# A change to a kernel

A Trainium2 kernel in Tile for eight cores. Each change is traced through the code before it is run; then its result is given, and at the end why.

## The inputs

From the reference program:

~~~python
D_MODEL = 1024
BATCH = 1
SEQ = 1024
DEPTH = 1
HEAD_DIM = 64
Q_BLOCK = 128
EPS = 1e-6
A_HEADS = 8
A_W = A_HEADS * HEAD_DIM
B_HEADS = 8
B_W = B_HEADS * HEAD_DIM
B_Q_RANK = 256
B_KV_RANK = 128
IDX_HEADS = 8
IDX_DIM = 32
IDX_TOPK_MAX = 256
C_GROUPS = ((128, 1), (512, 4), (2048, 16))
C_HEADS_PER_GROUP = 4
C_HEADS = C_HEADS_PER_GROUP * len(C_GROUPS)
C_W = C_HEADS * HEAD_DIM
IN_WIDTHS = (A_W, A_W, A_W, A_HEADS, A_W,
             B_Q_RANK, B_KV_RANK, IDX_DIM, IDX_HEADS, B_W,
             C_W, C_W, C_W, C_W,
             D_MODEL, D_MODEL, D_MODEL)
D_IN = sum(IN_WIDTHS)
kernel_name = "hybrid_fox_dsa_dilated_gated"
F32 = jnp.float32
_drawn_inputs = setup_float32
def setup_float32(seed: int = 0) -> dict:
    key = jax.random.key(0)
    ks = jax.random.split(key, 16)
    nrm = lambda k, shape, fan_in: jax.random.normal(k, shape, F32) * (fan_in ** -0.5)
    return {
        "x": jax.random.normal(ks[0], (BATCH, SEQ, D_MODEL), F32),
        "norm_g": 1.0 + 0.05 * jax.random.normal(ks[1], (DEPTH, D_MODEL), F32),
        "w_in": nrm(ks[2], (DEPTH, D_MODEL, D_IN), D_MODEL),
        "b_forget": 1.0 + 0.5 * jax.random.normal(ks[3], (DEPTH, A_HEADS), F32),
        "g_cq": 1.0 + 0.05 * jax.random.normal(ks[4], (DEPTH, B_Q_RANK), F32),
        "w_uq": nrm(ks[5], (DEPTH, B_Q_RANK, B_W), B_Q_RANK),
        "w_uq_idx": nrm(ks[6], (DEPTH, B_Q_RANK, IDX_HEADS * IDX_DIM), B_Q_RANK),
        "g_ckv": 1.0 + 0.05 * jax.random.normal(ks[7], (DEPTH, B_KV_RANK), F32),
        "w_ukv": nrm(ks[8], (DEPTH, B_KV_RANK, 2 * HEAD_DIM), B_KV_RANK),
        "w_a": nrm(ks[9], (DEPTH, A_W, D_MODEL), A_W),
        "w_b": nrm(ks[10], (DEPTH, B_W, D_MODEL), B_W),
        "w_c": nrm(ks[11], (DEPTH, C_W, D_MODEL), C_W),
        "w_o": nrm(ks[12], (DEPTH, D_MODEL, D_MODEL), D_MODEL),
        "final_g": 1.0 + 0.05 * jax.random.normal(ks[13], (D_MODEL,), F32),
    }
def setup_float32(seed=0):
    import zlib
    import numpy as np
    out = dict(_drawn_inputs(seed))
    spreads = {}
    factors = {'g_ckv': 6.884}
    for name, (base, spread) in spreads.items():
        noise = np.random.default_rng([zlib.crc32(name.encode()), seed]).standard_normal(out[name].shape)
        drawn = base * np.exp(spread * noise) if base else spread * noise
        out[name] = __import__('jax').numpy.asarray(drawn.astype(out[name].dtype))
    for name, factor in factors.items():
        out[name] = (out[name] * factor).astype(out[name].dtype)
    return out
def setup_inputs():
    return {k: jnp.asarray(v).astype(jnp.bfloat16) for k, v in setup_float32(0).items()}
~~~

## The kernel

This version passes the check below. Parts that the changes do not touch are left out, as marked.

~~~python
import numpy as np
import ml_dtypes
from concourse import mybir
import concourse.bass as bass
from contextlib import ExitStack
from concourse.kernels.custom_comms.mesh import tile_mesh_allgather_device
# ... lines 7 to 12 stand in the diff
NEG = -1e30
EPS = 1e-6
G = [list(range(8))]
WIDTHS = (512, 512, 512, 8, 512, 256, 128, 32, 8, 512, 768, 768, 768, 768, 1024, 1024, 1024)
OFF = [0] + np.cumsum(WIDTHS).tolist()
(QA, KA, VA, FA, ZA, CQ, CKV, KIDX, WIDX, ZB, QC, KC, VC, ZC, GA, GB, GC, _) = OFF
def input_shard_spec():
    return {"x": (None, ("core_a", "core_b", "hbm"), None)}
def _tables():
    q = np.arange(128)[:, None]
    slopes = np.exp2(-8.0 * (np.arange(12) + 1.0) / 12)
    diag = np.where(np.arange(128)[None, :] <= q, 0.0, NEG)
    ct = np.zeros((8, 128, 1152))
    dist = 128 + q - np.arange(256)[None, :]
    band = (dist >= 0) & (dist <= 128)
    j = np.arange(128)
    same = (j[:, None] % 2) == (j[None, :] % 2)
    dd = (j[:, None] - j[None, :]) // 2
    for r in range(8):
        t, p = r // 2, r % 2
        first = band & ((np.arange(256)[None, :] >= 128) | (p == 1))
        ct[r, :, 0:256] = np.where(first, -slopes[t] * dist, NEG)
        ct[r, :, 256:512] = np.where(band, -slopes[t] * dist, NEG)
        for qo in range(2):
            for k_o in range(2):
                d1 = 2 * (j[:, None] - j[None, :]) + qo - k_o
                o = 512 + 256 * qo + 128 * k_o
                ct[r, :, o:o + 128] = np.where((d1 >= 0) & (d1 <= 128), -slopes[4 + t] * 4.0 * d1, NEG)
        ct[r, :, 1024:1152] = np.where(same & (dd >= 0), -slopes[8 + t] * 16.0 * dd, NEG)
    cm = np.zeros((8, 128, 1024))
    for r in range(8):
        cm[r] = np.where(np.arange(1024)[None, :] <= 128 * r + q, 0.0, NEG)
    kaug = np.zeros((33, 1024))
    pos = np.arange(1024)
    kaug[0] = (pos // 8) * 8
    kaug[32] = pos % 8
    qaug = np.zeros((33, 8, 128))
    for h in range(8):
        qaug[0, h] = qaug[32, h] = 2.0 ** -(h + 1)
    u8 = np.triu(np.ones((8, 8)), 1)
    b = lambda a: np.ascontiguousarray(a).astype(ml_dtypes.bfloat16)
    f = lambda a: np.ascontiguousarray(a).astype(np.float32)
    return dict(ident=b(np.eye(128)), identf=f(np.eye(128)), diag=b(diag), ct=f(ct), cm=b(cm),
                kaug=b(kaug), qaug=b(qaug.reshape(33, 1024)), u8=f(u8))
def kernel(tc, ins, outs):
    nc = tc.nc
    T = {k: nc.inline_tensor(v, name="tab_" + k) for k, v in _tables().items()}
    x = ins["x"][0]
    w_in = ins["w_in"][0].rearrange("(t p) d -> p t d", p=128)
    out = outs[0]
    pid = nc.sync.partition_id()
    ppid = nc.tensor.partition_id()
    par = ppid % 2
    spar = pid % 2
    th = pid // 2
    with tc.sbuf_pool(name="sb", bufs=1) as sb, \
            tc.sbuf_pool(name="wk", bufs=2) as wk, \
            tc.psum_pool(name="big", bufs=2) as big, \
# ... lines 71 to 77 stand in the diff
                flip[0] ^= 1
                eng = "a" if flip[0] else "v"
            if eng == "a":
                return nc.scalar.copy(o, i)
            return nc.vector.tensor_copy(o, i)
        def bigt():
            return big.tile([128, 1024], F32, name="bigt")
        def smt():
            return smp.tile([128, 512], F32, name="smt")
        def tpt():
            return tpp.tile([128, 8, 128], BF, name="tpt")
        def lgt():
            return wk.tile([128, 1024], F32, name="lg", bufs=3)
        def Pt():
            return wk.tile([128, 1024], BF, name="P", bufs=3)
        def ptt():
            return wk.tile([128, 8, 128], BF, name="pt", bufs=3)
        def weave(*specs):
            live = [[g, n] for g, n in specs]
            while live:
                for e in list(live):
                    for _ in range(e[1]):
                        if next(e[0], "end") == "end":
                            live.remove(e)
                            break
        def run(g):
            for _ in g:
                pass
        nc.scalar.preload_act_table_set("natural_log_exp_and_others")
        hT = sb.tile([128, 1024, 8], BF, name="hT", tag="hT")
        kvg = sb.tile([128, 8, 256], BF, name="kvg")
# ... lines 109 to 112 left out
        cc = es.enter_context(tc.collective(replica_groups=G, shared_outs=[hT[:], kvg[:], gr[:], yar[:], ycr[:]], sems=5))
        sems = list(cc.sems)
        def send(dst, src, whole, ns, **pat):
            sem = sems.pop(0)
            inc = cc.remote_dma_broadcast_einops(dst, src, remote_sem=sem, **pat)
            cc.wait_inc(sem, inc, acquire=[whole[:]], expected_ns=ns)
        xo = sb.tile([128, 1024], BF, name="xo")
        nc.sync.dma_start(out=xo[:], in_=x)
        ident = sb.tile([128, 128], BF, name="ident")
        nc.scalar.dma_start(out=ident[:], in_=T["ident"][:, :])
        gbc = sb.tile([128, 1024], BF, name="gbc", tag="fgb")
        nc.sync.dma_start(out=gbc[:], in_=ins["norm_g"][0].partition_broadcast(128))
        w424 = sb.tile([128, 8, 512], BF, name="w424", tag="w424")
        nc.sync.dma_start(out=w424[:, :, 0:424], in_=w_in[:, :, CQ:ZB])
        cqbc = sb.tile([128, 256], BF, name="cqbc")
        nc.scalar.dma_start(out=cqbc[:], in_=ins["g_cq"][0].partition_broadcast(128))
        ckvbc = sb.tile([128, 128], BF, name="ckvbc")
        nc.scalar.dma_start(out=ckvbc[:], in_=ins["g_ckv"][0].partition_broadcast(128))
# ... lines 131 to 175 stand in the diff
        for e in range(2):
# ... lines 177 to 233 stand in the diff
        nc.sync.dma_start(out=kTb[64:97, :], in_=T["kaug"][:, :])
        yc = sb.tile([128, 8, 102], F32, name="yc")
        nc.gpsimd.memset(yc[:], 0.0)
        c12 = dr.tile([1024, 68], F32, name="c12")
        nc.sync.dma_start(out=c12[:, :].rearrange("(s p) f -> p s f", p=128), in_=yc[:, :, 0:68])
        wa = sb.tile([128, 4, 1024], BF, name="wa", tag="w424")
        nc.sync.dma_start(out=wa[:], in_=ins["w_a"][0].rearrange("(t p) d -> p t d", p=128))
        wc = sb.tile([128, 6, 1024], BF, name="wc")
        nc.sync.dma_start(out=wc[:], in_=ins["w_c"][0].rearrange("(t p) d -> p t d", p=128))
# ... lines 243 to 246 left out
        def aqk_gen():
            for c in range(2):
                ps = smt()
                for k in range(8):
                    nc.tensor.matmul(ps[:], w1[:, k, 0:128], hT[:, 512 * c:512 * c + 512, k], start=(k == 0), stop=(k == 7))
                    if k == 3:
                        yield
                nc.scalar.mul(qTA[0:64, c * 512:(c + 1) * 512], ps[0:64, :], 0.125)
# ... lines 255 to 263 stand in the diff
        t = tpt()
        for i in range(4):
# ... lines 266 to 291 stand in the diff
        fr = sb.tile([128, 8], F32, name="fr")
        def va_gen():
            for r0, n in ((0, 3), (3, 3), (6, 2)):
                ps = smt()
                psv = ps[:, 0:129 * n].rearrange("p (a d) -> p a d", a=n)
                for a in range(n):
                    for k in range(8):
# ... lines 299 to 319 stand in the diff
                nc.tensor.matmul(b[0:64, c * 512:(c + 1) * 512], wukv[:, 0:64], kvg[:, 4 * c:4 * c + 4, 0:128], start=True, stop=True)
            copy(kTb[0:64, :], b[0:64, :], "a")
            ps = smt()
            psv = ps[:].rearrange("p (k d) -> p k d", k=8)
            for k in range(8):
                nc.tensor.matmul(psv[:, k, :], kvg[:, k, 0:128], wukv[:, 64:128], start=True, stop=True)
            copy(vb[:, :, 0:64], psv, "a")
            yield
            ps = smt()
            psv = ps[:].rearrange("p (i q) -> p i q", i=4)
            for i in range(4):
                for k in range(2):
                    nc.tensor.matmul(psv[:, i, :], wuq[:, k, i * 128:(i + 1) * 128], cqT[:, k, :], start=(k == 0), stop=(k == 1))
            qv = qTb[:].rearrange("p (i e) q -> p i e q", e=2)
            nc.scalar.mul(qv[0:64, :, 0, :], psv[0:64, :, :], 0.125)
            nc.scalar.mul(qv[0:64, :, 1, :], psv[64:128, :, :], 0.125)
            yield
        vb = sb.tile([128, 8, 65], BF, name="vb")
        nc.gpsimd.memset(vb[:, :, 64:65], 1.0)
        def forget_gen():
            lf = sb.tile([128, 8], F32, name="lf")
            f1 = sb.tile([128, 8], F32, name="f1")
            nc.vector.tensor_scalar(fr[:], fr[:], bfg[:], None, A.add)
            nc.scalar.activation(f1[:], fr[:], F.Abs)
            nc.scalar.activation(f1[:], f1[:], F.Exp, scale=-1.0)
            nc.scalar.activation(f1[:], f1[:], F.Ln, bias=onet[:])
            nc.vector.scalar_tensor_tensor(lf[:], fr[:], 0.0, f1[:], A.min, A.subtract)
            yield
# ... lines 348 to 352 left out
            nc.vector.tensor_tensor_scan(cs[:], lft[:], lft[:], 0.0, A.add, A.bypass)
            yield
# ... lines 355 to 358 left out
            nc.vector.tensor_scalar(cs[:], cs[:], base[:], -1.0, A.add, A.mult)
            ch = sb.tile([8, 2, 128], BF, name="ch")
            nc.vector.tensor_copy(ch[:, 0, :], cs[:])
            nc.vector.tensor_tensor(ch[:, 1, :], cs[:], ch[:, 0, :], A.subtract)
            nc.gpsimd.dma_start(out=kTA[64:65, :].rearrange("a (b q) -> a b q", b=8), in_=ch[:, 0, :])
            nc.gpsimd.dma_start(out=kTA[96:97, :].rearrange("a (b q) -> a b q", b=8), in_=ch[:, 1, :])
            yield
        gz = sb.tile([128, 8, 608], BF, name="gz")
        def gate_gen():
            for rr in range(8):
                ps = smt()
                for k in range(8):
# ... lines 371 to 378 stand in the diff
                nc.scalar.activation(gz[:, rr, 224:608], ps[:, 0:384], F.Tanh, scale=0.5)
                yield
# ... lines 381 to 404 stand in the diff
            u = sb.tile([128, 1], F32, name="u")
            ju = sb.tile([128, 1024], U16, name="ju")
            nc.vector.memset(cand[:], 32768.0)
            for bit in range(15, -1, -1):
                v = float(1 << bit)
                nc.vector.tensor_scalar(ju[:], sq[:], cand[:], 0.0, A.is_ge, A.add, accum_out=cnt[:])
# ... lines 411 to 418 stand in the diff
        kT0 = sb.tile([64, 640], BF, name="kT0")
        qT1 = sb.tile([64, 512], BF, name="qT1")
        kT1 = sb.tile([64, 512], BF, name="kT1")
        qT2 = sb.tile([64, 512], BF, name="qT2")
        kT2 = sb.tile([64, 512], BF, name="kT2")
        v12 = sb.tile([128, 4, 130], BF, name="v12")
        for c in (64, 129):
            nc.gpsimd.memset(v12[:, :, c:c + 1], 1.0)
        h2 = hT[:].rearrange("p (i m b) k -> p k b m i", m=4, b=2)
        def cproj_gen():
            prev = 896 - par * 512
            ps = smt()
# ... lines 431 to 437 stand in the diff
                nc.tensor.matmul(ps[0:64, 0:128], w1[:, k, 192:256], hT[:, bass.ds(prev, 128), k], start=(k == 0), stop=(k == 7))
            copy(kT0[:, 0:128], ps[0:64, 0:128], "a")
            yield
            for c0, qT, kT in ((256, qT1, kT1), (384, qT2, kT2)):
                ps = smt()
# ... lines 443 to 449 stand in the diff
                psv = ps[:, 0:256].rearrange("p (a d) -> p a d", a=2)
                for a in range(2):
                    for k in range(8):
                        nc.tensor.matmul(psv[:, a, :], h2[:, k, bass.ds(par, 1), a0 + a, :], w1[:, k, 641:769], start=(k == 0), stop=(k == 7))
                copy(v12[:, a0:a0 + 2, :].rearrange("p a (g d) -> p a g d", g=2)[:, :, :, 0:64], psv.rearrange("p a (g d) -> p a g d", g=2), "a")
                yield
        def trans(P, nb, eng):
            t = tpt()
            for i in range(nb):
                nc.tensor.transpose(t[:, i, :], P[:, i * 128:(i + 1) * 128], ident[:])
            pt = ptt()
            copy(pt[:, 0:nb, :], t[:, 0:nb, :], eng)
            return pt
        ya = sb.tile([128, 8, 64], BF, name="ya")
        def aatt_gen():
            rc = sb.tile([128, 8], F32, name="rc")
            nmA = sb.tile([128, 8], F32, name="nmA")
            st = {}
            def second(i):
                st["t", i] = trans(st.pop(i), i + 1, "a" if i % 2 else "v")
            def third(i):
                pt = st.pop(("t", i))
                pv = smt() if i % 4 == 0 else st["pv"]
                st["pv"] = pv
                for kb in range(i + 1):
                    nc.tensor.matmul(pv[:, (i % 4) * 128:(i % 4) * 128 + 65], pt[:, kb, :], vA[:, kb, :], start=(kb == 0), stop=(kb == i))
                if i % 4 == 3:
                    pvv = pv[:].rearrange("p (b d) -> p b d", b=4)
                    i0 = i - 3
                    nc.vector.reciprocal(rc[:, i0:i0 + 4], pvv[:, :, 64])
                    nc.vector.tensor_tensor(ya[:, i0:i0 + 4, :], pvv[:, :, 0:64], rc[:, i0:i0 + 4].unsqueeze(2).broadcast_to([128, 4, 64]), A.mult)
            for i in range(8):
                W = (i + 1) * 128
                b = bigt()
                for c in range(0, W, 512):
                    e = min(W, c + 512)
                    last = e == W
                    nc.tensor.matmul(b[:, c:e], qTA[:, i * 128:(i + 1) * 128], kTA[:, c:e], start=True, stop=not last)
                    if last:
                        nc.tensor.matmul(b[:, W - 128:W], ident[:], diag[:], start=False, stop=True)
                nc.vector.tensor_reduce(nmA[:, i:i + 1], b[:, 0:W], X, A.max, negate=True)
                P = Pt()
                nc.scalar.activation(P[:, 0:W], b[:, 0:W], F.Exp, bias=nmA[:, i:i + 1])
                st[i] = P
                yield
                if i:
                    second(i - 1)
                if i > 1:
                    third(i - 2)
            yield
            second(7)
            third(6)
            yield
            third(7)
            send(yar[:], ya[:], yar, 3000, rearrange="R P S F -> S P R F")
        def catt_gen():
# ... lines 506 to 511 left out
            for i in range(4):
                vb0 = [v0[:, bass.ds(prevb if i == 0 else par * 4 + (i - 1), 1), :], v0[:, bass.ds(par * 4 + i, 1), :]]
                jobs.append((qT0[:, i * 128:(i + 1) * 128], kT0[:, i * 128:i * 128 + 256], 256, 0 if i == 0 else 256, vb0))
# ... lines 515 to 520 left out
            def first(g):
                b = bigt()
                P = Pt()
                lg = lgt()
# ... lines 525 to 531 left out
                for n in range(4):
# ... lines 533 to 535 left out
                    nc.vector.tensor_tensor_reduce(out=lg[:, o:o + W], in0=b[:, o:o + W], in1=ctab[:, tb:tb + W], op0=A.add, op1=A.min, scale=-1.0, scalar=3e38, accum_out=nm[:, c:c + 1])
                    nc.scalar.activation(P[:, o:o + W], lg[:, o:o + W], F.Exp, bias=nm[:, c:c + 1], scale=-1.0)
                return P, pos
            def second(g, P, pos):
                t = tpt()
                s = 0
                for n in range(4):
                    W = jobs[4 * g + n][2]
                    for a in range(W // 128):
                        nc.tensor.transpose(t[:, s, :], P[:, pos[n] + a * 128:pos[n] + (a + 1) * 128], ident[:])
                        s += 1
                pt = ptt()
                copy(pt[:, 0:s, :], t[:, 0:s, :], "a")
# ... lines 549 to 562 left out
            for n, g in enumerate((1, 2, 0)):
                st[g] = first(g)
                yield
                if n:
                    gp = (1, 2, 0)[n - 1]
                    second(gp, *st[gp])
                    if gp == 2:
                        nc.sync.dma_start(out=cv[bass.ds(spar, 1)].rearrange("a i t f -> (a i) t f"), in_=co[:].rearrange("p t g f -> p t (g f)"))
                        nc.sync.dma_start(out=yc[:, :, 34:102], in_=c12[:, :].rearrange("(s p) f -> p s f", p=128))
            yield
            second(0, *st[0])
            nc.sync.dma_start(out=yc[:, bass.ds(spar * 4, 4), 0:34], in_=co0[:])
            send(ycr[:], yc[:], ycr, 4000, rearrange="R P S F -> S P R F")
            yield
        yzb = sb.tile([128, 512], BF, name="yzb")
        ybn = sb.tile([128, 8, 64], BF, name="ybn")
        def batt_gen():
            nmB = sb.tile([128, 8], F32, name="nmB")
            rcB = sb.tile([128, 8], F32, name="rcB")
            st = {}
            def second(h):
                st["t", h] = trans(st.pop(h), 8, "a" if h % 4 else "v")
            def third(h):
                pt = st.pop(("t", h))
                pv = smt() if h % 4 == 0 else st["pv"]
                st["pv"] = pv
                for kb in range(8):
                    nc.tensor.matmul(pv[:, (h % 4) * 128:(h % 4) * 128 + 65], pt[:, kb, :], vb[:, kb, :], start=(kb == 0), stop=(kb == 7))
                if h % 4 == 3:
                    pvv = pv[:].rearrange("p (b d) -> p b d", b=4)
                    h0 = h - 3
                    nc.vector.reciprocal(rcB[:, h0:h0 + 4], pvv[:, :, 64])
                    nc.vector.tensor_tensor(ybn[:, h0:h0 + 4, :], pvv[:, :, 0:64], rcB[:, h0:h0 + 4].unsqueeze(2).broadcast_to([128, 4, 64]), A.mult)
            for h in range(8):
                b = bigt()
                for c in range(2):
                    nc.tensor.matmul(b[:, c * 512:(c + 1) * 512], qTb[:, h, :], kTb[:, c * 512:(c + 1) * 512], start=True, stop=True)
                lg = lgt()
                nc.vector.tensor_tensor_reduce(out=lg[:], in0=b[:], in1=mb[:], op0=A.add, op1=A.min, scale=-1.0, scalar=3e38, accum_out=nmB[:, h:h + 1])
                P = Pt()
                nc.scalar.activation(P[:], lg[:], F.Exp, bias=nmB[:, h:h + 1], scale=-1.0)
                st[h] = P
                yield
                if h:
                    second(h - 1)
                if h > 1:
                    third(h - 2)
            yield
            second(7)
            third(6)
            yield
            third(7)
        yT = sb.tile([128, 14, 128], BF, name="yT")
        macc = sb.tile([128, 1024], F32, name="macc", tag="acc")
        gv = lambda c: gr[:, :, 224 + 128 * c:352 + 128 * c]
        v8 = lambda ap: ap.rearrange("p (a d) -> p a d", a=8)
        def branch(yz, c0, n, wt):
            t = tpt()
            for i in range(n):
                nc.tensor.transpose(t[:, i, :], yz[:, i * 128:(i + 1) * 128], ident[:])
            copy(yT[:, c0:c0 + n, :], t[:, 0:n, :])
            b = bigt()
# ... lines 625 to 630 left out
        def abranch():
            nc.vector.tensor_tensor(yza[:].rearrange("p (s d) -> p s d", s=8), yar[:], gr[:, :, 0:64], A.mult)
            return branch(yza, 0, 4, wa)
        def cbranch():
            fv = ycr[:].rearrange("p (t e) (g f) -> p e g t f", e=2, g=3)
            md = sb.tile([128, 2, 12], F32, name="md")
            for v in range(2):
                nc.vector.tensor_tensor(md[:, v, :].rearrange("p (g t) -> p g t", g=3), fv[:, 0, :, :, 32 + v], fv[:, 1, :, :, 32 + v], A.add)
            ov = ycr[:].rearrange("p (t e) (g f) -> p g e t f", e=2, g=3)
            oc = sb.tile([128, 12, 64], BF, name="oc")
            for g in range(3):
                nc.vector.tensor_tensor(oc[:, 4 * g:4 * g + 4, :], ov[:, g, 0, :, 0:32].bitcast(BF), ov[:, g, 1, :, 0:32].bitcast(BF), A.add)
            nmx = sb.tile([128, 4], F32, name="nmx")
            mgt = md[:, 1, :].rearrange("p (g t) -> p t g", g=3)
            nc.vector.tensor_reduce(nmx[:], mgt, X, A.min)
            ee = sb.tile([128, 12], F32, name="ee")
            eg = ee[:].rearrange("p (g t) -> p g t", g=3)
            nc.vector.tensor_tensor(eg, nmx[:].unsqueeze(1).broadcast_to([128, 3, 4]), md[:, 1, :].rearrange("p (g t) -> p g t", g=3), A.subtract)
            nc.scalar.activation(ee[:], ee[:], F.Exp)
            dd = sb.tile([128, 12], F32, name="dd")
            nc.vector.tensor_tensor(dd[:], ee[:], md[:, 0, :], A.mult)
            ssum = sb.tile([128, 4], F32, name="ssum")
            nc.vector.tensor_reduce(ssum[:], dd[:].rearrange("p (g t) -> p t g", g=3), X, A.add)
            nc.vector.reciprocal(ssum[:], ssum[:])
            nc.vector.tensor_tensor(eg, eg, ssum[:].unsqueeze(1).broadcast_to([128, 3, 4]), A.mult)
            gc_ = lgt()
            nc.vector.tensor_tensor(gc_[:, 0:768].rearrange("p (h d) -> p h d", h=12), oc[:], ee[:].unsqueeze(2).broadcast_to([128, 12, 64]), A.mult)
            nc.vector.tensor_tensor(yzc[:].rearrange("p (r d) -> p r d", r=8), gc_[:, 0:768].rearrange("p (r d) -> p r d", r=8), gr[:, :, 128:224], A.mult)
            b = branch(yzc, 8, 6, wc)
            mt = lgt()
            nc.vector.scalar_tensor_tensor(v8(mt[:]), gv(2), 1.0, v8(b[:]), A.add, A.mult)
            nc.vector.tensor_tensor(macc[:], macc[:], mt[:], A.add)
        gg = gate_gen()
# ... lines 664 to 690 stand in the diff
        cbranch()
        b = abranch()
        mg = sb.tile([128, 1024], BF, name="mg", tag="lo")
        mT = sb.tile([128, 8, 128], BF, name="mT")
        mt = lgt()
        for e in range(2):
            h5 = slice(512 * e, 512 * e + 512)
            v4 = lambda ap: ap.rearrange("p (a d) -> p a d", a=4)
            nc.vector.scalar_tensor_tensor(v4(mt[:, h5]), gv(0)[:, 4 * e:4 * e + 4, :], 1.0, v4(b[:, h5]), A.add, A.mult)
            nc.vector.tensor_tensor(mg[:, h5], macc[:, h5], mt[:, h5], A.add)
            t = tpt()
            for k in range(4):
                nc.tensor.transpose(t[:, k, :], mg[:, (4 * e + k) * 128:(4 * e + k + 1) * 128], ident[:])
            copy(mT[:, 4 * e:4 * e + 4, :], t[:, 0:4, :], "a")
        b = bigt()
# ... lines 706 to 709 left out
        yo = lgt()
        yg = lgt()
        of = sb.tile([128, 1024], BF, name="of", tag="hi")
        junk = wk.tile([128, 1024], BF, name="junk", bufs=1)
        ssf = sb.tile([128, 2], F32, name="ssf")
        rsf = sb.tile([128, 1], F32, name="rsf")
        for e in range(2):
            h5 = slice(512 * e, 512 * e + 512)
            nc.vector.scalar_tensor_tensor(yo[:, h5], b[:, h5], 0.25, xo[:, h5], A.mult, A.add)
            nc.scalar.activation(junk[:, h5], yo[:, h5], F.Square, accum_out=ssf[:, e:e + 1])
            nc.vector.tensor_tensor(yg[:, h5], yo[:, h5], fgb[:, h5], A.mult)
        nc.vector.tensor_tensor(rsf[:], ssf[:, 0:1], ssf[:, 1:2], A.add)
        nc.scalar.activation(rsf[:], rsf[:], F.Ln, bias=epst[:], scale=1.0 / 1024)
        nc.scalar.activation(rsf[:], rsf[:], F.Exp, scale=-0.5)
        nc.vector.tensor_scalar(of[:, 0:512], yg[:, 0:512], rsf[:], None, A.mult)
        nc.scalar.mul(of[:, 512:1024], yg[:, 512:1024], rsf[:])
        es.close()
        og = sb.tile([128, 8, 1024], BF, name="og", tag="w1")
        tile_mesh_allgather_device(tc, og[:], of[:], "R p f -> S p R f", replica_groups=G)
        nc.sync.dma_start(out=out[0].rearrange("(r p) d -> p r d", p=128), in_=og[:])
~~~

## The check

Each version is built for the chip and then run in the instruction-level simulator with its race detector on. The run must end, and the outputs must be finite and agree with the reference within bounds. A version can fail by a data race, a semaphore race, a deadlock, NaN or inf, wrong values, a read of memory that it has not written, or a refusal by the build. The simulator fills memory that was never written with NaN and refuses most reads of bytes that still belong to an earlier tile. Tile gives a tile its slot at its first write; tiles of one tag take their slots in the order in which the code first writes them, while other ready work may be reordered; a deadlock over slots is found when the kernel is built.

## Change 1, to the kernel above

~~~diff
--- before.py
+++ after.py
@@ -7,6 +7,7 @@
 BF = mybir.dt.bfloat16
 F32 = mybir.dt.float32
 U16 = mybir.dt.uint16
+H16 = mybir.dt.float16
 A = mybir.AluOpType
 F = mybir.ActivationFunctionType
 X = mybir.AxisListType.X
@@ -71,7 +72,7 @@
             tc.psum_pool(name="tp", bufs=2) as tpp, \
             tc.psum_pool(name="sm", bufs=2) as smp, \
             tc.tile_pool(name="dr", bufs=1, space=bass.MemoryType.DRAM) as dr, \
-            tc.manual_schedule(engines={mybir.EngineType.PE, mybir.EngineType.SP}):
+            tc.manual_schedule(engines={mybir.EngineType.PE, mybir.EngineType.SP, mybir.EngineType.Activation, mybir.EngineType.DVE}):
         flip = [0]
         def copy(o, i, eng=None):
             if eng is None:
@@ -131,45 +132,45 @@
         wuqi = sb.tile([128, 2, 256], BF, name="wuqi")
         nc.scalar.dma_start(out=wuqi[:], in_=ins["w_uq_idx"][0].rearrange("(t p) d -> p t d", p=128))
         w1 = sb.tile([128, 8, 1024], BF, name="w1", tag="w1")
-        for o, c in [(QA, 0), (KA, 64), (VA, 512)]:
-            nc.sync.dma_start(out=w1[:, :, c:c + 64], in_=w_in[:, :, bass.ds(pid * 64 + o, 64)])
-        nc.sync.dma_start(out=w1[:, :, 576:577], in_=w_in[:, :, bass.ds(pid + FA, 1)])
+        def w1load(o, c, idx=pid, n=64):
+            nc.sync.dma_start(out=w1[:, :, c:c + n], in_=w_in[:, :, bass.ds(idx * n + o, n)])
+        w1load(QA, 0)
+        w1load(KA, 64)
+        zw = sb.tile([128, 640], BF, name="zw")
+        nc.vector.memset(zw[:], 0.0)
         epst = sb.tile([128, 1], F32, name="epst")
         nc.vector.memset(epst[:], EPS)
         onet = sb.tile([128, 1], F32, name="onet")
         nc.vector.memset(onet[:], 1.0)
-        def rms(src, n, name):
-            junk = wk.tile([128, 1024], BF, name="junk", bufs=1)
-            ss = sb.tile([128, 1], F32, name="ss" + name)
-            rs = sb.tile([128, 1], F32, name="rs" + name)
-            nc.scalar.activation(junk[:, 0:n], src, F.Square, accum_out=ss[:])
-            nc.scalar.activation(ss[:], ss[:], F.Ln, bias=epst[:], scale=1.0 / n)
-            nc.scalar.activation(rs[:], ss[:], F.Exp, scale=-0.5)
-            return rs
-        zw = sb.tile([128, 640], BF, name="zw")
-        nc.vector.memset(zw[:], 0.0)
         def warm(n):
             for _ in range(n):
                 ps = smt()
                 nc.tensor.matmul(ps[:], zw[:, 0:128], zw[:, 128:640], start=True, stop=True)
-        warm(11)
-        rs0 = rms(xo[:], 1024, "x")
+        warm(9)
+        junk = wk.tile([128, 1024], BF, name="junk", bufs=1)
+        ss0 = sb.tile([128, 1], F32, name="ss0")
+        rs0 = sb.tile([128, 1], F32, name="rs0")
+        nc.scalar.activation(junk[:], xo[:], F.Square, accum_out=ss0[:])
+        nc.scalar.activation(ss0[:], ss0[:], F.Ln, bias=epst[:], scale=1.0 / 1024)
+        nc.scalar.activation(rs0[:], ss0[:], F.Exp, scale=-0.5)
+        gx = lgt()
+        nc.vector.tensor_tensor(gx[:], xo[:], gbc[:], A.mult)
         hi = sb.tile([128, 1024], BF, name="hi", tag="hi")
-        nc.vector.scalar_tensor_tensor(hi[:], xo[:], rs0[:], gbc[:], A.mult, A.mult)
+        lo = sb.tile([128, 1024], BF, name="lo", tag="lo")
         hoT = sb.tile([128, 128, 8], BF, name="hoT")
         hov = hoT[:].rearrange("p r k -> p k r")
+        loT = sb.tile([128, 8, 128], BF, name="loT")
+        hs = [slice(0, 512), slice(512, 1024)]
+        for e in range(2):
+            nc.vector.tensor_scalar(hi[:, hs[e]], gx[:, hs[e]], rs0[:], None, A.mult)
         for e in range(2):
             t = tpt()
             for k in range(4):
                 nc.tensor.transpose(t[:, k, :], hi[:, (4 * e + k) * 128:(4 * e + k + 1) * 128], ident[:])
-            hcp = copy(hov[:, 4 * e:4 * e + 4, :], t[:, 0:4, :], "av"[e])
+            nc.scalar.copy(hov[:, 4 * e:4 * e + 4, :], t[:, 0:4, :])
         send(hT[:].rearrange("p (R r) k -> p R (r k)", R=8), hoT[:].rearrange("p r k -> p (r k)"), hT, 8000, repeat="R p f -> S p R f")
-        hf = lgt()
-        with tc.issue_after(hcp.ins):
-            nc.vector.scalar_tensor_tensor(hf[:], xo[:], rs0[:], gbc[:], A.mult, A.mult)
-        lo = sb.tile([128, 1024], BF, name="lo", tag="lo")
-        nc.vector.tensor_tensor(lo[:], hf[:], hi[:], A.subtract)
-        loT = sb.tile([128, 8, 128], BF, name="loT")
+        for e in range(2):
+            nc.vector.scalar_tensor_tensor(lo[:, hs[e]], gx[:, hs[e]], rs0[:], hi[:, hs[e]], A.mult, A.subtract)
         ps = smt()
         for k in range(8):
             nc.tensor.matmul(ps[:, 0:424], hov[:, k, :], w424[:, k, 0:424], start=(k == 0), stop=False)
@@ -177,57 +178,67 @@
             t = tpt()
             for k in range(4):
                 nc.tensor.transpose(t[:, k, :], lo[:, (4 * e + k) * 128:(4 * e + k + 1) * 128], ident[:])
-            copy(loT[:, 4 * e:4 * e + 4, :], t[:, 0:4, :], "av"[e])
+            nc.vector.tensor_copy(loT[:, 4 * e:4 * e + 4, :], t[:, 0:4, :])
         for k in range(8):
             nc.tensor.matmul(ps[:, 0:424], loT[:, k, :], w424[:, k, 0:424], start=False, stop=(k == 7))
         pj = sb.tile([128, 424], F32, name="pj")
         nc.vector.tensor_copy(pj[:], ps[:, 0:424])
-        ko = KIDX - CQ
+        ko, wo = KIDX - CQ, WIDX - CQ
+        ss2 = sb.tile([128, 2], F32, name="ss2")
+        rs2 = sb.tile([128, 2], F32, name="rs2")
+        nc.scalar.activation(junk[:, 0:128], pj[:, 256:384], F.Square, scale=128.0 ** -0.5, accum_out=ss2[:, 0:1])
+        nc.scalar.activation(junk[:, 128:384], pj[:, 0:256], F.Square, scale=1.0 / 16, accum_out=ss2[:, 1:2])
+        nc.scalar.activation(ss2[:], ss2[:], F.Ln, bias=epst[:])
+        nc.scalar.activation(rs2[:], ss2[:], F.Exp, scale=-0.5)
+        sgn = sb.tile([128, 8], F32, name="sgn")
+        nc.scalar.activation(sgn[:], pj[:, wo:wo + 8], F.Sign)
+        absw = sb.tile([128, 8], F32, name="absw")
+        nc.scalar.activation(absw[:], pj[:, wo:wo + 8], F.Abs)
         kst = sb.tile([128, 96], BF, name="kst")
-        rsk = rms(pj[:, 256:384], 128, "k")
         nc.vector.tensor_copy(kst[:, 0:32], pj[:, ko:ko + 32])
         nc.vector.tensor_copy(kst[:, 64:96], pj[:, ko:ko + 32])
         nc.vector.tensor_tensor(kst[:, 32:64], pj[:, ko:ko + 32], kst[:, 0:32], A.subtract)
         ckn = sb.tile([128, 128], BF, name="ckn")
-        nc.vector.scalar_tensor_tensor(ckn[:], pj[:, 256:384], rsk[:], ckvbc[:], A.mult, A.mult)
+        nc.vector.scalar_tensor_tensor(ckn[:], pj[:, 256:384], rs2[:, 0:1], ckvbc[:], A.mult, A.mult)
+        cqn = sb.tile([128, 256], F32, name="cqn")
+        nc.vector.scalar_tensor_tensor(cqn[:], pj[:, 0:256], rs2[:, 1:2], cqbc[:], A.mult, A.mult)
         ag2 = sb.tile([128, 256], BF, name="ag2")
-        nc.gpsimd.memset(ag2[:], 0.0)
+        nc.gpsimd.memset(ag2[96:128, 128:256], 0.0)
         t = tpt()
         nc.tensor.transpose(t[0:96, 1, :], kst[:], ident[:])
         nc.tensor.transpose(t[:, 0, :], ckn[:], ident[:])
-        nc.vector.tensor_copy(ag2[:, 0:128], t[:, 0, :])
-        nc.vector.tensor_copy(ag2[0:96, 128:256], t[0:96, 1, :])
+        nc.scalar.copy(ag2[:, 0:128], t[:, 0, :])
+        nc.scalar.copy(ag2[0:96, 128:256], t[0:96, 1, :])
         send(kvg[:], ag2[:], kvg, 4000, repeat="R p f -> S p R f")
         tick = dr.tile([1, 8], BF, name="tick")
-        nc.sync.dma_start(out=tick[:, :], in_=hoT[0:1, 127:128, :].rearrange("a r k -> a (r k)"))
+        nc.sync.dma_start(out=tick[:, :], in_=ag2[0:1, 128:136])
+        w1load(VA, 512)
+        w1load(FA, 576, n=1)
+        w1load(VC, 577, th)
         cmask = sb.tile([128, 1024], BF, name="cmask")
         nc.sync.dma_start(out=cmask[:], in_=T["cm"][bass.ds(pid, 1), :, :].rearrange("a p d -> (a p) d"))
-        wgt = sb.tile([128, 8, 608], BF, name="wgt", tag="wgt")
-        def wload(o, c, n):
-            nc.sync.dma_start(out=wgt[:, :, c:c + n], in_=w_in[:, :, bass.ds(pid * n + o, n)])
-        wload(ZA, 0, 64)
-        wload(ZB, 64, 64)
-        tick2 = dr.tile([1, 8], BF, name="tick2")
-        nc.sync.dma_start(out=tick2[:, :], in_=ag2[0:1, 128:136])
         bfg = sb.tile([128, 1], BF, name="bfg")
         nc.sync.dma_start(out=bfg[:], in_=ins["b_forget"][0, bass.ds(pid, 1)].partition_broadcast(128))
         u8 = sb.tile([8, 8], F32, name="u8")
         nc.sync.dma_start(out=u8[:], in_=T["u8"][:, :])
         identf = sb.tile([128, 128], F32, name="identf")
         nc.sync.dma_start(out=identf[:], in_=T["identf"][:, :])
-        for o, c, n in [(ZC, 128, 96), (GA, 224, 128), (GB, 352, 128), (GC, 480, 128)]:
-            wload(o, c, n)
+        for g in range(3):
+            w1load(QC + 256 * g, 128 + 128 * g, th)
+            w1load(KC + 256 * g, 192 + 128 * g, th)
+        w1load(VC + 256, 641, th)
+        w1load(VC + 512, 705, th)
         wuq = sb.tile([128, 2, 512], BF, name="wuq")
         nc.sync.dma_start(out=wuq[:], in_=ins["w_uq"][0].rearrange("(t p) d -> p t d", p=128))
         wukv = sb.tile([128, 128], BF, name="wukv")
         nc.sync.dma_start(out=wukv[:], in_=ins["w_ukv"][0])
-        for g in range(3):
-            for o, c in [(QC, 128 + 128 * g), (KC, 192 + 128 * g), (VC, 577 + 64 * g)]:
-                nc.sync.dma_start(out=w1[:, :, c:c + 64], in_=w_in[:, :, bass.ds(th * 64 + (o + 256 * g), 64)])
+        wgt = sb.tile([128, 8, 608], BF, name="wgt", tag="wgt")
+        for o, c, n in [(ZA, 0, 64), (ZB, 64, 64), (ZC, 128, 96), (GA, 224, 128), (GB, 352, 128), (GC, 480, 128)]:
+            nc.sync.dma_start(out=wgt[:, :, c:c + n], in_=w_in[:, :, bass.ds(pid * n + o, n)])
+        ctab = sb.tile([128, 1152], F32, name="ctab")
+        nc.sync.dma_start(out=ctab[:], in_=T["ct"][bass.ds(pid, 1), :, :].rearrange("a p d -> (a p) d"))
         diag = sb.tile([128, 128], BF, name="diag")
         nc.sync.dma_start(out=diag[:], in_=T["diag"][:, :])
-        ctab = sb.tile([128, 1152], F32, name="ctab")
-        nc.sync.dma_start(out=ctab[:], in_=T["ct"][bass.ds(pid, 1), :, :].rearrange("a p d -> (a p) d"))
         qTb = sb.tile([97, 8, 128], BF, name="qTb")
         kTb = sb.tile([97, 1024], BF, name="kTb")
         nc.sync.dma_start(out=qTb[64:97, :, :].rearrange("p h q -> p (h q)"), in_=T["qaug"][:, :])
@@ -255,9 +266,6 @@
                 copy(kTA[0:64, c * 512:(c + 1) * 512], ps[64:128, :], "a")
                 yield
         aq = aqk_gen()
-        rsc = rms(pj[:, 0:256], 256, "c")
-        cqn = sb.tile([128, 256], F32, name="cqn")
-        nc.vector.scalar_tensor_tensor(cqn[:], pj[:, 0:256], rsc[:], cqbc[:], A.mult, A.mult)
         cqh = sb.tile([128, 2, 256], BF, name="cqh")
         nc.vector.tensor_copy(cqh[:, 0, :], cqn[:])
         nc.vector.tensor_tensor(cqh[:, 1, :], cqn[:], cqh[:, 0, :], A.subtract)
@@ -266,26 +274,28 @@
             nc.tensor.transpose(t[:, i, :], cqh[:, i // 2, (i % 2) * 128:(i % 2) * 128 + 128], ident[:])
         cqT = sb.tile([128, 4, 128], BF, name="cqT")
         nc.vector.tensor_copy(cqT[:], t[:, 0:4, :])
-        next(aq)
         ps = smt()
         for i in range(4):
             nc.tensor.matmul(ps[:, 0:256], cqT[:, i, :], wuqi[:, i % 2, :], start=(i == 0), stop=(i == 3))
         next(aq)
         qst = sb.tile([128, 8, 96], BF, name="qst")
         psv = ps[:, 0:256].rearrange("p (h d) -> p h d", h=8)
-        nc.scalar.copy(qst[:, :, 0:32], psv)
-        nc.vector.tensor_copy(qst[:, :, 32:64], psv)
-        nc.vector.tensor_tensor(qst[:, :, 64:96], psv, qst[:, :, 32:64], A.subtract)
+        nc.vector.tensor_copy(qst[:, :, 0:32], psv)
+        nc.vector.tensor_tensor(qst[:, :, 64:96], psv, qst[:, :, 0:32], A.subtract)
+        nc.scalar.copy(qst[:, :, 32:64], qst[:, :, 0:32])
+        wmx = sb.tile([128, 2], F32, name="wmx")
+        nc.vector.tensor_reduce(wmx[:, 0:1], absw[:], X, A.max)
+        nc.vector.tensor_reduce(wmx[:, 1:2], qst[:, :, 0:32], mybir.AxisListType.XY, A.max, apply_absolute_value=True)
+        nc.vector.tensor_scalar(wmx[:], wmx[:], 1e-15, None, A.max)
+        nc.vector.reciprocal(wmx[:], wmx[:])
+        nc.vector.tensor_scalar(absw[:], absw[:], wmx[:, 0:1], wmx[:, 1:2], A.mult, A.mult)
         t = tpt()
         for h in range(8):
             nc.tensor.transpose(t[0:96, h, :], qst[:, h, :], ident[:])
         qsT = sb.tile([96, 8, 128], BF, name="qsT")
         nc.vector.tensor_copy(qsT[:], t[0:96, :, :])
-        wo = WIDX - CQ
-        absw = sb.tile([128, 8], F32, name="absw")
-        sgn = sb.tile([128, 8], F32, name="sgn")
-        nc.scalar.activation(absw[:], pj[:, wo:wo + 8], F.Abs)
-        nc.scalar.activation(sgn[:], pj[:, wo:wo + 8], F.Sign)
+        dg = sb.tile([128, 8, 128], H16, name="dg")
+        nc.vector.tensor_tensor(dg[:], ident[:].unsqueeze(1).broadcast_to([128, 8, 128]), sgn[:].unsqueeze(2).broadcast_to([128, 8, 128]), A.mult)
         nat = sb.tile([128, 8, 130], BF, name="nat")
         vA = nat[:, :, 0:65]
         v0 = nat[:, :, 65:130]
@@ -299,21 +309,36 @@
                         nc.tensor.matmul(psv[:, a, :], hT[:, (r0 + a) * 128:(r0 + a + 1) * 128, k], w1[:, k, 512:641], start=(k == 0), stop=(k == 7))
                     if a < n - 1:
                         yield
-                nc.vector.tensor_copy(fr[:, r0:r0 + n], psv[:, :, 64])
+                nc.scalar.copy(fr[:, r0:r0 + n], psv[:, :, 64])
                 copy(nat[:, r0:r0 + n, 0:129], psv, "a")
                 yield
             for c in (64, 129):
                 nc.gpsimd.memset(nat[:, :, c:c + 1], 1.0)
-        acc = sb.tile([128, 1024], F32, name="acc", tag="acc")
+        acc = bigt()
+        val = sb.tile([128, 1024], BF, name="val")
         def score_gen():
+            prev = None
+            def add(h, r):
+                for c in range(2):
+                    nc.tensor.matmul(acc[:, hs[c]], dg[:, h, :], r[:, hs[c]], start=False, stop=(h == 7))
             for h in range(8):
-                b = bigt()
+                r = wk.tile([128, 1024], H16, name="rl", tag="P", bufs=3)
                 for c in range(2):
-                    nc.tensor.matmul(b[:, c * 512:(c + 1) * 512], qsT[:, h, :], kvg[0:96, 4 * c:4 * c + 4, 128:256], start=True, stop=True)
-                r = lgt()
-                nc.scalar.activation(r[:], b[:], F.Relu, scale=absw[:, h:h + 1])
-                nc.vector.scalar_tensor_tensor(acc[:], r[:], sgn[:, h:h + 1], (cmask if h == 0 else acc)[:], A.mult, A.add)
-                yield
+                    b = tpp.tile([128, 512], F32, name="sct", tag="tpt")
+                    nc.tensor.matmul(b[:], qsT[:, h, :], kvg[0:96, 4 * c:4 * c + 4, 128:256], start=True, stop=True)
+                    if c:
+                        nc.vector.tensor_scalar(r[:, hs[c]], b[:], 0.0, absw[:, h:h + 1], A.max, A.mult)
+                    else:
+                        nc.scalar.activation(r[:, hs[c]], b[:], F.Relu, scale=absw[:, h:h + 1])
+                yield
+                if h == 0:
+                    for c in range(2):
+                        nc.tensor.matmul(acc[:, hs[c]], ident[:], cmask[:, hs[c]], start=True, stop=False)
+                    nc.vector.tensor_scalar(val[:], cmask[:], -1.0, None, A.is_ge)
+                else:
+                    add(h - 1, prev)
+                prev = r
+            add(7, prev)
         def bkv_gen():
             b = bigt()
             for c in range(2):
@@ -371,8 +396,8 @@
                     nc.tensor.matmul(ps[:, 0:224], hT[:, rr * 128:(rr + 1) * 128, k], wgt[:, k, 0:224], start=(k == 0), stop=(k == 7))
                 tz = wk.tile([128, 224], F32, name="tz")
                 nc.scalar.activation(tz[:], ps[:, 0:224], F.Tanh, scale=0.5)
+                yield
                 nc.vector.scalar_tensor_tensor(gz[:, rr, 0:224], tz[:], 1.0, ps[:, 0:224], A.add, A.mult)
-                yield
                 ps = smt()
                 for k in range(8):
                     nc.tensor.matmul(ps[:, 0:384], hT[:, rr * 128:(rr + 1) * 128, k], wgt[:, k, 224:608], start=(k == 0), stop=(k == 7))
@@ -381,24 +406,19 @@
             send(gr[:], gz[:], gr, 6000, rearrange="R P S F -> S P R F")
         mb = sb.tile([128, 1024], BF, name="mb")
         def topk_gen():
-            val = sb.tile([128, 1024], BF, name="val")
-            nc.vector.tensor_scalar(val[:], cmask[:], -1.0, None, A.is_ge)
             mx = sb.tile([128, 1], F32, name="mx")
             mn = sb.tile([128, 1], F32, name="mn")
+            rg = sb.tile([128, 1], F32, name="rg")
+            qb = sb.tile([128, 1], F32, name="qb")
+            sq = sb.tile([128, 1024], U16, name="sq")
             nc.vector.tensor_reduce(mx[:], acc[:], X, A.max)
             jf = lgt()
             nc.vector.tensor_tensor_reduce(out=jf[:], in0=acc[:], in1=val[:], op0=A.mult, op1=A.max, scale=-1.0, scalar=-3e38, accum_out=mn[:])
-            yield
-            rg = sb.tile([128, 1], F32, name="rg")
             nc.vector.tensor_scalar(rg[:], mx[:], mn[:], 1e-20, A.add, A.add)
             nc.vector.reciprocal(rg[:], rg[:])
             nc.vector.tensor_scalar(rg[:], rg[:], 65533.0, None, A.mult)
-            lb = sb.tile([128, 1], F32, name="lb")
-            nc.vector.tensor_scalar(lb[:], mn[:], -1.0, None, A.mult)
-            q1 = lgt()
-            nc.vector.tensor_scalar(q1[:], acc[:], lb[:], lb[:], A.max, A.subtract)
-            sq = sb.tile([128, 1024], U16, name="sq")
-            nc.vector.scalar_tensor_tensor(sq[:], q1[:], rg[:], val[:], A.mult, A.add)
+            nc.vector.tensor_scalar(qb[:], mn[:], rg[:], 1.0, A.mult, A.add)
+            nc.scalar.activation(sq[:], acc[:], F.Relu, bias=qb[:], scale=rg[:])
             yield
             cand = sb.tile([128, 1], F32, name="cand")
             cnt = sb.tile([128, 1], F32, name="cnt")
@@ -411,8 +431,7 @@
                 nc.vector.tensor_scalar(u[:], cnt[:], 255.5, v, A.is_ge, A.mult)
                 nxt = float(1 << (bit - 1)) if bit else 0.0
                 nc.vector.scalar_tensor_tensor(cand[:], u[:], nxt - v, cand[:], A.add, A.add)
-                if bit % 2 == 0:
-                    yield
+                yield
             nc.vector.tensor_scalar(cand[:], cand[:], 1.0, None, A.max)
             nc.vector.tensor_scalar(mb[:], sq[:], cand[:], NEG, A.is_lt, A.mult)
         qT0 = sb.tile([64, 512], BF, name="qT0")
@@ -431,7 +450,7 @@
             for k in range(8):
                 nc.tensor.matmul(ps[:], w1[:, k, 128:256], hT[:, bass.ds(par * 512, 512), k], start=(k == 0), stop=(k == 7))
             nc.scalar.mul(qT0[:], ps[0:64, :], 0.125)
-            copy(kT0[:, 128:640], ps[64:128, :], "v")
+            copy(kT0[:, 128:640], ps[64:128, :], "a")
             yield
             ps = smt()
             for k in range(8):
@@ -443,7 +462,7 @@
                 for k in range(8):
                     nc.tensor.matmul(ps[:], w1[:, k, c0:c0 + 128], h2[:, k, bass.ds(par, 1), :, :], start=(k == 0), stop=(k == 7))
                 nc.scalar.mul(qT[:], ps[0:64, :], 0.125)
-                copy(kT[:], ps[64:128, :], "v")
+                copy(kT[:], ps[64:128, :], "a")
                 yield
             for a0 in (0, 2):
                 ps = smt()
@@ -664,27 +683,29 @@
         fg = forget_gen()
         va = va_gen()
         sg = score_gen()
+        cp = cproj_gen()
+        bk = bkv_gen()
         for h in range(8):
             next(sg)
             if next(aq, 1) is not None:
                 next(va, None)
+        run(sg)
         run(va)
-        next(fg)
-        next(gg)
-        next(fg)
-        next(gg)
-        next(fg)
-        run(bkv_gen())
-        weave((topk_gen(), 1), (gg, 1))
+        tk = topk_gen()
+        next(tk)
+        for g in (fg, cp, fg, cp, fg, cp, cp, cp, cp, bk, bk, bk):
+            next(g, None)
+            next(tk, None)
+        weave((tk, 1), (gg, 1))
         wb = sb.tile([128, 4, 1024], BF, name="wb", tag="wgt")
         nc.sync.dma_start(out=wb[:], in_=ins["w_b"][0].rearrange("(t p) d -> p t d", p=128))
-        nc.scalar.preload_act_table_set("natural_log_exp_and_others")
-        weave((batt_gen(), 1), (cproj_gen(), 1))
         wos = sb.tile([128, 8, 1024], BF, name="wos", tag="hT")
         nc.sync.dma_start(out=wos[:], in_=ins["w_o"][0].rearrange("(t p) d -> p t d", p=128))
         fgb = sb.tile([128, 1024], BF, name="fgb", tag="fgb")
         nc.sync.dma_start(out=fgb[:], in_=ins["final_g"][:].partition_broadcast(128))
-        weave((catt_gen(), 1), (aatt_gen(), 1))
+        nc.scalar.preload_act_table_set("natural_log_exp_and_others")
+        weave((batt_gen(), 1), (catt_gen(), 1))
+        weave((aatt_gen(), 1))
         nc.vector.tensor_tensor(yzb[:].rearrange("p (s d) -> p s d", s=8), ybn[:], gr[:, :, 64:128], A.mult)
         b = branch(yzb, 4, 4, wb)
         nc.vector.scalar_tensor_tensor(v8(macc[:]), gv(1), 1.0, v8(b[:]), A.add, A.mult)
~~~

### Trace

1. The diff, hunk by hunk.
 - Header: `H16` added; Activation and DVE join the manual schedule.
 - Prologue: `w1load`; nine warm matmuls; `rms` becomes inline sums; `gx` (tag lg) feeds `hi` and `lo`.
 - Projection: `ss2`/`rs2` hold two statistics; `sgn` and `absw` move up; the `ag2` memset shrinks.
 - Loads reordered on SP; one tick now reads `ag2`.
 - Index queries: `qst` writes reordered, `absw` normalised by `wmx`, `dg` added in fp16.
 - Scores: `acc` becomes a PSUM tile of `big`; `rl` uses tag P; `sct` uses tag tpt.
 - Gate: a yield moves between the tanh and its use of `ps`.
 - Top-k: `sq` comes from one Relu with bias `qb`.
 - cproj copies go to ScalarE; the main part weaves batt with catt, and aatt runs alone.

2. Statistics. The Square uses `scale=128.0 ** -0.5` for columns 256:384 and `1.0 / 16` for 0:256, so each sum is a mean over 128 and 256. Ln then needs only the EPS bias. `rs2[:, 0:1]` goes to `ckn`, and `[:, 1:2]` to `cqn`. Both columns are written before Ln reads them.

3. Is `ag2` fully written before the send? `[:, 0:128]` and `[0:96, 128:256]` come from the two ScalarE copies, and `[96:128, 128:256]` from the memset. The three cover all 128 x 256. The tick reads partition 0, columns 128:136, inside the second copy.

4. `w1` columns: Q 0, K 64, VA 512:576, FA 576, VC 577, 641, 705; for g = 0, 1, 2, QC at 128, 256, 384 and KC at 192, 320, 448. With `idx * n + o`, FA reads `pid + FA`, and VC reads `th * 64 + VC + 256 g`. These equal the removed loops. Every column has a writer before va and cproj read it.

5. PSUM. `big` is two tiles of 4 KiB, four banks; `tp` and `sm` are two banks each, eight in all. `sct` is 512 fp32, 2 KiB, the size of a tpt. `acc` takes one big slot at the first `start=True` matmul, and bkv takes the other; the next big tile comes in batt, after `sq` has read `acc`. Each half of `acc` is one bank, opened once by the `cmask` matmul and then added to with `start=False`. The Trainium skill's PSUM page says that the first matmul clears the written-bits of its bank and later ones accumulate where they are set; no other group opens in those banks meanwhile.

6. Score trips. h=0 writes `rl` 0 and yields; on resuming it opens `acc` and writes `val`. h=1 writes `rl` 1, yields, then adds 0. h=7 yields with 6 still to add; `run(sg)` adds 6 and 7, and 7 carries stop. At most two or three `rl` are live on three slots. `aq` has four yields: one used before, three at h=0..2, ended at h=3, after which va advances and `run(va)` finishes it. In sm, aq and the query `ps` hold two slots at most.

7. Does the fp16 `rl` overflow? `absw` is divided by its row maximum and by the largest |q|, so `rl` is bounded by the sum of 32 |k|, far below the fp16 limit. Rounding is about 2^-12 of a term. That could swap a key in a few rows close to the 256th place; it is small against the spacing there, though the sharp `g_ckv` makes a swap visible. The per-row scale does not change ranks.

8. Slots of tag P under the new weave. Order: B0, C0, B1, C1, then second(B0). C1 is the fourth tile on three slots, and ScalarE now runs in written order, so its Exp waits until B0 is released. Can that cycle? PE has only C1's matmuls before B0's transposes; these need a big slot freed by DVE reading C0's tile, already issued. B0's transposes then run and free the slot. Next ScalarE waits for C0's transposes, which follow B2's matmuls on PE; those need B1's tile read by DVE. C0's copy to `pt` lies after B2's Exp on ScalarE, and on PE only later work, such as the PV matmuls, needs it. No edge leads back.

9. Other tags there. lg: three slots, each lg released by its own Exp; C1's lg takes B0's slot and B2's takes C0's, both read by then. pt: B0, C0, B1 before third(B0), three slots. The aatt loop alone holds two P tiles. batt's `pv` holds one sm slot over four heads, the rest of catt's second being left out. The old weave of catt with aatt had the same four-tile pattern, but with ScalarE free; the trace above closes the ordered case.

10. Main list: fg gets three steps, its last yield lying after the kTA writes; cp gets six for six yields; bk needs two or three. All finish before the batt weave. `hT`'s last readers are gate and cproj, both before the `wos` load that reuses its slot; `wb` follows gate. The SP queue therefore waits only on earlier work.

11. Gate: `ps` and `tz` now live over a yield, while topk takes neither tag. The next `smt` takes the second slot.

12. Top-k arithmetic. `rg = 65533/(mx+mn+1e-20)`, `qb = mn*rg + 1`, `sq = relu(acc*rg + qb)`. A masked entry is about -1e30 times rg, negative, so 0; the row minimum gives 1 and the maximum 65534, which fits U16. With one valid key (row 0 of core 0) and a positive score, mn is 0, qb 1 and sq 65534. With a negative score a, mn = -a, the sum is 0, and rg is 6.55e24; the +1 is lost in `qb`, and the Relu's operand is 0 or a rounding residue of either sign. A 0 falls below `cand` = 1, so row 0 would be masked everywhere and its B branch would average all keys. The removed code subtracted first and added `val` after, so it was exact there. This needs a negative score of key 0 in row 0, about an even chance, and touches one row of 1024. In other rows the minimum cancels to about 1 unless |min| is hundreds of times the range.

13. Weighing. No ordering or slot fault was found, and reads have writers. The riskiest new access is the fourth P tile with ScalarE in order, closed by PE reaching B0's transposes without needing the stalled Exp. What remains is a value risk: row 0 of `sq`, dependent on the sign of one score and on the bounds, plus fp16 swaps. The forecast is a pass, with wrong values as the alternative.

Verdict before the run: it passes the check (chance of passing: 66 in 100).

### Result

The version produced NaN or inf.

~~~text
concourse.bass_interp.WorkerFailure: Worker process crashed during simulation: 1 (exit code 1)
Worker 1 raised bass_rust.NonfiniteError: dt.float32@bigt_352_set:[[1024, 128], [1, 1024]]_scaled_and_biased has 1023 nonfinite elements, 0.780487060546875%
~~~

## Trying a fix

The failing operand is a 128 x 1024 `bigt` tile, scaled and biased: `acc` in the Relu that writes `sq`. 1023 of 131072 elements is the printed 0.7805%, the masked keys of a row with one valid key, so row 0 of core 0. With a negative score a, `mx` is a, `mn` is -a, and the sum is 1e-20. `rg` becomes 6.55e24, and -1e30 times it exceeds fp32's 3.4e38. Step 12 found this `rg` but took the masked product for an ordinary negative number. The new Relu line set it off: the old code clamped `acc` before scaling. A repair can bound `rg` and also keep the offset of 1 beside `mn*rg`. Capping `rg` gives both and keeps the single ScalarE pass; a bias of 1.5 leaves room for rounding.

~~~diff
--- before.py
+++ after.py
@@ -417,6 +417,6 @@
             nc.vector.tensor_scalar(rg[:], mx[:], mn[:], 1e-20, A.add, A.add)
             nc.vector.reciprocal(rg[:], rg[:])
-            nc.vector.tensor_scalar(rg[:], rg[:], 65533.0, None, A.mult)
-            nc.vector.tensor_scalar(qb[:], mn[:], rg[:], 1.0, A.mult, A.add)
+            nc.vector.tensor_scalar(rg[:], rg[:], 65533.0, 1e5, A.mult, A.min)
+            nc.vector.tensor_scalar(qb[:], mn[:], rg[:], 1.5, A.mult, A.add)
             nc.scalar.activation(sq[:], acc[:], F.Relu, bias=qb[:], scale=rg[:])
             yield
~~~

Masked products stay near -1e35, finite, and Relu makes them 0. For scores of tens, `mn*rg` is a few million with a spacing of at most 0.5, so the lowest valid key still gives about 1.5 and is kept; the top is 65534.5, inside U16. The cap binds only below a range of 0.655, unlikely in rows with more than 256 keys. The untested batt and catt weave and the fp16 swaps remain as risks; a pass is likelier. Chance of passing: 77 in 100.

The patched version passed the check.

The run confirms that bounding `rg` removes the infinite product and that the outputs stay within bounds; the two changed lines were not tested apart, and the patched version was not run on a chip. It cures the fault and keeps the single Relu. Bounding `rg` is not the only possible repair: a clamp of `acc` to the row's lower bound before the scaling, as in the removed lines, also keeps the product finite. The masked products are near -1e35 only where the cap binds; elsewhere `rg` is smaller, and so are they. The cap gives up resolution: rows whose range is below 0.655 use fewer of the U16 codes. The bias of 1.5 was not proven necessary.

## Why change 1 failed

The deciding rule is the fp32 range applied to the operand before the Relu, together with the message's nonfinite check. Before the change, `A.max` with `lb` raised every masked entry to the row's lower bound before `rg` multiplied it. A positive score below about 2e-4 would overflow too; the sign is inferred, not printed.

On a chip only the checker objects to this -inf, which the Relu is meant to turn into the 0 that masked keys should have.

The trace in hindsight. Step 12 found the right row and its huge `rg`, but followed only the valid key. For masked entries it wrote "negative, so 0" and never worked out the size of the product. It did not ask whether a value before the Relu could be infinite, though `NEG = -1e30` and the added `1e-20` were both printed. Step 13 then ranked this row as a value risk only, although nonfinite values on the way count as a failure.

Of the removed code, step 12 credited only the order of subtraction and `val`, and not the clamp.

The second fault named there, `qb` losing its +1, is met in the patched version by the same cap: for a negative score a of ordinary size, `mn*rg` is 1e5 times |a|, small enough to keep the 1.5. Its effect in the failing version was not run.

Step 7's "about 2^-12" understates the worst case: fp16 rounding can reach 2^-11 of a term. In a row with masked keys, step 12's "the row minimum gives 1" holds only for a minimum at or below zero: the masked products are 0, so `mn` is never negative there, and a positive minimum gets more than 1.

To carry over. When a clamp before a scaling is replaced by a fused scale, bias and Relu, multiply the mask constant by the largest scale that the degenerate row (one valid key, score at or below zero) can give, and compare it with the fp32 limit.
